# A change to a kernel

A Trainium2 kernel in raw Bass. Each change is traced through the code before it is run; then its result is given, and at the end why.

## The inputs

From the reference program:

~~~python
D_MODEL = 1024
BATCH = 1
SEQ = 1024
DEPTH = 2
DEC_BATCH = 8
DEC_SEQ = 4
PAST_LEN = 2048
PAGE_SIZE = 128
N_PAIRS = DEPTH // 2
N_META = 16
H_A = 4
DK_A = 128
DV_A = 128
H_B = 4
DK_B = 128
DV_B = 128
H_C = 4
DC = 64
H_D = 4
DH_D = 128
H_I = 4
D_IDX = 64
TOPK_MAX = 256
D_FF = 2816
CONV_W = 3
ROPE_THETA = 500000.0
ROT_FRAC = 4
CHUNK = 64
QBLK = 128
EPS = 1e-6
REC_COLS = (H_A * DK_A, H_A * DK_A, H_A * DV_A, H_A * DV_A, H_B * DK_B, H_B * DK_B, H_B * DV_B, H_B * DV_B, 2 * H_B)
ATT_COLS = (H_C * 2 * DC, H_C * 2 * DC, H_C * 2 * DC, H_D * DH_D, DH_D, DH_D, H_I * D_IDX, D_IDX, H_I)
REC_OUT = H_A * DV_A + H_B * DV_B
ATT_OUT = H_C * 2 * DC + H_D * DH_D
kernel_name = 'hybrid_hgrn2_mlstm_diffattn_dsa_step'
~~~

The reference program's inputs, by name, type and shape:

~~~text
x_prompt: float32 [1, 1024, 1024]
x_sample: float32 [8, 4, 1024]
state_hgrn: float32 [1, 8, 4, 128, 128]
state_mlstm_C: float32 [1, 8, 4, 128, 128]
state_mlstm_n: float32 [1, 8, 4, 128]
state_mlstm_m: float32 [1, 8, 4]
state_ffn_conv: float32 [2, 8, 2, 2816]
cache_diff_k: float32 [1, 160, 128, 4, 128]
cache_diff_v: float32 [1, 160, 128, 4, 128]
cache_dsa_k: float32 [1, 160, 128, 128]
cache_dsa_v: float32 [1, 160, 128, 128]
cache_idx_k: float32 [1, 160, 128, 64]
page_table: int32 [8, 16]
meta_tokens: float32 [16, 1024]
norm_gains: float32 [2, 4, 1024]
w_in_rec: float32 [1, 1024, 4104]
b_gates_rec: float32 [1, 2, 4]
lb_logits: float32 [2, 512]
g_norm_hgrn: float32 [1, 128]
g_norm_mlstm: float32 [1, 128]
w_out_rec: float32 [1, 1024, 1024]
w_in_att: float32 [1, 1024, 2628]
diff_lambda: float32 [1, 4, 64]
g_norm_diff: float32 [1, 128]
w_out_att: float32 [1, 1024, 1024]
w_ffn_up: float32 [2, 1024, 5632]
ffn_conv_w: float32 [2, 3, 2816]
ffn_conv_b: float32 [2, 2816]
w_ffn_down: float32 [2, 2816, 1024]
~~~

## The kernel

This version passes the check below. Parts that the changes do not touch are left out, as marked.

~~~python
import math
from contextlib import ExitStack
import numpy as np
import concourse.bass as bass
from concourse import mybir
P = 128
F32 = mybir.dt.float32
F32R = mybir.dt.float32r
U32 = mybir.dt.uint32
I32 = mybir.dt.int32
ACT = mybir.ActivationFunctionType
ALU = mybir.AluOpType
AX = mybir.AxisListType
D = 1024
KD = D // P
SEQ, N_META = 1024, 16
TP = SEQ + N_META
DB, DT = 8, 4
TS = DB * DT
# ... lines 20 to 22 left out
PTAIL = TP - (NT - 1) * P
# ... lines 24 to 30 left out
DC = 64
# ... lines 32 to 57 left out
def norm_rows(nc, tag, const, consts, x_in, gain, h_t, w_gates, gates):
    ident = const["ident"]
    with ExitStack() as ctx:
        def sb(name, shape):
            return ctx.enter_context(nc.sbuf_tensor(f"{tag}_{name}", shape, F32))
        used, sems = [], ExitStack()
        def sem(name):
            used.append(sems.enter_context(nc.semaphore(f"{tag}_{name}")))
            return used[-1]
# ... lines 67 to 73 left out
        ps_t = ctx.enter_context(nc.psum_tensor(f"{tag}_pst", [P, 2, KD, P], F32))
# ... lines 75 to 129 left out
        def _(act):
# ... lines 131 to 138 left out
            for m in range(NT):
# ... lines 140 to 147 left out
                nc.scalar.activation(xn[0:r, m % 2, :], xt[0:r, m % NX, :], ACT.Copy,
                                     scale=stat[0:r, m, 3:4]).then_inc(xn_done, 1)
# ... lines 150 to 175 left out
def load_first(sp, first, loaded):
    _, w_sb, w_dram = first
    sp.dma_start(w_sb[:], w_dram).then_inc(loaded, 16)
def split_first(nc, pool, first, loaded, high, split):
    w2, w_sb, _ = first
    pool.wait_ge(loaded, 16)
    nc.gpsimd.tensor_copy(w2[:, 0, :], w_sb[:]).then_inc(high, 1)
    pool.wait_ge(high, 1)
    nc.gpsimd.tensor_tensor(w2[:, 1, :], w_sb[:], w2[:, 0, :].bitcast(F32), ALU.subtract).then_inc(split, 1)
    pool.wait_ge(split, 1)
def project_add_norm(nc, tag, const, x_in, act_t, kb, w_dram, gain_post, x_out, gain_next, h_t, parts=False, depth=3,
                     first=None, up=None, ps_up=None):
    ident = const["ident"]
    with ExitStack() as ctx:
        def sb(name, shape, dt=F32):
            return ctx.enter_context(nc.sbuf_tensor(f"{tag}_{name}", shape, dt))
        used, sems = [], ExitStack()
        def sem(name):
            used.append(sems.enter_context(nc.semaphore(f"{tag}_{name}")))
            return used[-1]
# ... lines 196 to 210 left out
        if h_t is not None:
# ... lines 212 to 214 left out
            ps_t = ctx.enter_context(nc.psum_tensor(f"{tag}_pst", [P, KD, P], F32))
# ... lines 216 to 283 left out
        def _(pe):
            def first_up(two, c):
                t0, tw = CH[c]
                pe.wait_ge(up_split, two + 1)
# ... lines 288 to 329 left out
        def _(pool):
            clear_retired(pool)
            for s in range(STEPS):
# ... lines 333 to 338 left out
                nc.gpsimd.tensor_tensor(l2[:, s % depth, 1, 0:n], act_t(k, t0, n), l2[:, s % depth, 0, 0:n].bitcast(F32),
                                        ALU.subtract).then_inc(l_split, 1)
            if up:
                up_w, up_w2, _ = up
                for two in range(2):
                    pool.wait_ge(up_in, 16 * (two + 1))
                    nc.gpsimd.tensor_copy(up_w2[:, two, 0], up_w[:]).then_inc(up_high, 1)
                    pool.wait_ge(up_high, two + 1)
                    nc.gpsimd.tensor_tensor(up_w2[:, two, 1], up_w[:], up_w2[:, two, 0].bitcast(F32),
                                            ALU.subtract).then_inc(up_split, 1)
                pool.wait_ge(up_split, 2)
        @block.scalar
        def _(act):
            for s in range(END):
# ... lines 353 to 396 left out
                if m is not None:
# ... lines 398 to 401 left out
                    nc.scalar.activation(xn[0:r, m % 2, :], xt[0:r, m % NX, :], ACT.Copy,
                                         scale=stat[0:r, m, 7:8]).then_inc(xn_done, 1)
        @block.vector
        def _(dve):
            chain = [0]
            def link(ins):
                chain[0] += 1
                ins.then_inc(dve_chain, 1)
                dve.wait_ge(dve_chain, chain[0])
            for s in range(END):
                if E0 <= s < STEPS:
                    dve.wait_ge(w_high, s + 1 - E0)
                    nc.vector.tensor_tensor(w2[:, s % depth, 1, :], w_sb[s % 2][:], w2[:, s % depth, 0, :].bitcast(F32),
                                            ALU.subtract).then_inc(w_split, 1)
# ... lines 416 to 448 left out
                if m is not None:
# ... lines 450 to 453 left out
                    if not parts:
                        nc.vector.tensor_tensor(h_t[:, :, c], ps_t[:, :, 0:r], g, ALU.mult).then_inc(h_done, 1)
                        continue
                    nc.vector.tensor_tensor(whole[:, :, 0:r], ps_t[:, :, 0:r], g, ALU.mult).then_inc(h_done, 1)
                    dve.wait_ge(h_done, m + 1)
                    link(nc.vector.tensor_copy(h_t[:, 0, :, c], whole[:, :, 0:r]))
                    nc.vector.tensor_tensor(h_t[:, 1, :, c], whole[:, :, 0:r], h_t[:, 0, :, c].bitcast(F32),
                                            ALU.subtract).then_inc(h_parts, 1)
# ... lines 462 to 468 left out
def gate_rows(nc, const, consts, gates, b_gates, m0, lb_logits, rows, cols, lb, one_lb, m_out):
    ident = const["ident"]
    with ExitStack() as ctx:
        def sb(name, shape, dt=F32):
            return ctx.enter_context(nc.sbuf_tensor(f"g_{name}", shape, dt))
        used, sems = [], ExitStack()
        def sem(name):
            used.append(sems.enter_context(nc.semaphore(f"g_{name}")))
            return used[-1]
# ... lines 478 to 493 left out
        loaded, f_out, abs_done, ln_done = (sem(x) for x in ("loaded", "f_out", "abs_done", "ln_done"))
# ... lines 495 to 506 left out
        def _(sp):
            for dst, src in ((m0s[:], m0), (lg[:], lb_logits)):
                sp.dma_start(dst, src).then_inc(loaded, 16)
            with nc.allow_non_contiguous_dma(reason="eight gate biases"):
                sp.dma_start(bg[:], b_gates.rearrange("(two h) -> h two", two=2)).then_inc(loaded, 16)
# ... lines 512 to 528 left out
        def _(act):
            act.wait_ge(loaded, 48)
# ... lines 531 to 535 left out
            nc.scalar.activation(lgx[:, 1:3, :], lg[:], ACT.Exp).then_inc(lb_exp, 1)
            act.wait_ge(abs_done, 1)
            nc.scalar.activation(te[:], ta[:], ACT.Exp, scale=-1.0).then_inc(achain, 1)
# ... lines 539 to 541 left out
            nc.scalar.activation(rows[:, 1, :], mp[:], ACT.Exp).then_inc(rows_exp, 1)
            act.wait_ge(cols_ready, 2)
            nc.scalar.activation(cs[:, 1, :], cs[:, 1, :], ACT.Exp).then_inc(achain, 1)
            nc.scalar.activation(cs[:, 2, :], mr[:], ACT.Exp, scale=-1.0).then_inc(achain, 1)
# ... lines 546 to 548 left out
        def _(dve):
            n = [0]
            def link(ins):
                n[0] += 1
                ins.then_inc(chain_s, 1)
                dve.wait_ge(chain_s, n[0])
            dve.wait_ge(loaded, 48)
# ... lines 556 to 558 left out
            nc.vector.tensor_tensor(lg[:], lg[:], lgx[:, 0, :].unsqueeze(1).to_broadcast([P, 2, H]), ALU.subtract).then_inc(lb_sub, 1)
# ... lines 560 to 577 left out
            nc.vector.tensor_tensor(rows[:, 0, :], br[:], mr[:], ALU.subtract).then_inc(cols_ready, 1)
# ... lines 579 to 602 left out
def recurrent_mixers(nc, const, h_t, mix_t, w_units, states_a, states_b, rows, cols, lb, one_lb,
                     g_norms, new_a, new_b):
    ident = const["ident"]
    with ExitStack() as ctx:
        def sb(name, shape, dt=F32):
            return ctx.enter_context(nc.sbuf_tensor(f"r_{name}", shape, dt))
        def psum(name, shape):
            return ctx.enter_context(nc.psum_tensor(f"r_{name}", shape, F32))
        used, sems = [], ExitStack()
        def sem(name):
            used.append(sems.enter_context(nc.semaphore(f"r_{name}")))
            return used[-1]
# ... lines 615 to 639 left out
        ps_t = psum("pst", [P, 4, P])
        ps_u = psum("psu", [P, 512])
        ps_o = psum("pso", [P, 512])
# ... lines 643 to 862 left out
        def _(act):
            n = [0]
            def link(ins):
                n[0] += 1
                ins.then_inc(achain, 1)
                act.wait_ge(achain, n[0])
            scale = float(P) ** -0.5
            def evacuate(u, i):
# ... lines 871 to 876 left out
                if i < 6:
# ... lines 878 to 880 left out
                    nc.scalar.activation(dst, ps_p[:, g % 2, 0:tw], ACT.Copy, scale=s).then_inc(proj_free, 1)
# ... lines 882 to 890 left out
            for u in range(NU):
# ... lines 892 to 895 left out
                if u < H:
                    link(nc.scalar.activation(k, k, ACT.Sigmoid))
                    nc.scalar.activation(sq[:], g, ACT.Sigmoid).then_inc(acts, 1)
                    nc.scalar.activation(b_t[:], k, ACT.Ln, bias=lb[:, u:u + 1], scale=one_lb[:, u:u + 1]).then_inc(lf_ready, 1)
                else:
                    nc.scalar.activation(sq[:], g, ACT.Sigmoid).then_inc(acts, 1)
                for i in range(NG):
                    if u + 1 < NU and (i >= 2 or u == 0):
                        evacuate(u + 1, i)
                    if u < H:
                        if i == 1:
                            act.wait_ge(b_ready, u + 1)
                            nc.scalar.activation(e1[:], b_t[:], ACT.Exp).then_inc(e1_ready, 1)
                        if 2 <= i < 2 + LEVELS:
# ... lines 910 to 912 left out
                            nc.scalar.activation(dd[:, lv % 2, 0:w], dd[:, lv % 2, 0:w], ACT.Exp).then_inc(e_ready, 1)
                        if i == 9:
                            act.wait_ge(wm_ready, u + 1)
                            nc.scalar.activation(dd[:, 1, :], dd[:, 1, :], ACT.Exp).then_inc(w_ready, 1)
# ... lines 917 to 929 left out
                    if i == 11:
                        for gi, (m0, nn) in enumerate(groups):
                            act.wait_ge(kt_done, KG * u + gi + 1)
                            r = rows_of(m0)
                            if u < H:
                                nc.scalar.activation(kh[0:r, m0:m0 + nn, :], ps_t[0:r, 0:nn, :], ACT.Copy).then_inc(kt_used, 1)
                            else:
                                for j in range(nn):
                                    e = nc.scalar.activation(kh[0:r, m0 + j, :], ps_t[0:r, j, :], ACT.Copy,
                                                             scale=cols[0:r, m0 + j, 1, h:h + 1])
                                e.then_inc(kt_used, 1)
                    if i == NG - 1:
# ... lines 942 to 959 left out
                        for gi, (m0, nn) in enumerate(groups):
                            act.wait_ge(yt_done, KG * u + gi + 1)
                            r = rows_of(m0)
                            nc.scalar.activation(mix_t[:, u, m0 * P:m0 * P + (nn - 1) * P + r].rearrange("p (m t) -> p m t", t=r),
                                                 ps_t[:, 0:nn, 0:r], ACT.Copy).then_inc(yt_used, 1)
        @block.vector
        def _(dve):
            n = [0]
            def link(ins):
                n[0] += 1
                ins.then_inc(dchain, 1)
                dve.wait_ge(dchain, n[0])
# ... lines 972 to 981 left out
            def differences(u, lv):
# ... lines 983 to 987 left out
                nc.vector.tensor_tensor(dr, right, mid, ALU.subtract).then_inc(d_ready, 1)
# ... lines 989 to 1014 left out
            for u in range(NU):
# ... lines 1016 to 1025 left out
                if u < H:
# ... lines 1027 to 1045 left out
                    nc.vector.tensor_tensor(d2[:, TP:T].rearrange("p (b t) -> p b t", t=DT),
                                            b_t[:, TP + DT - 1:T:DT].unsqueeze(2).to_broadcast([P, DB, DT]),
                                            b_t[:, TP:T].rearrange("p (b t) -> p b t", t=DT), ALU.subtract).then_inc(wm_ready, 1)
# ... lines 1049 to 1126 left out
def ffn_up(nc, tag, h2, a_t, w_up, conv, conv_state, conv_out, w_sb, w2, first, ps):
    with ExitStack() as ctx:
        def sb(name, shape, dt=F32):
            return ctx.enter_context(nc.sbuf_tensor(f"{tag}_{name}", shape, dt))
        used, sems = [], ExitStack()
        def sem(name):
            used.append(sems.enter_context(nc.semaphore(f"{tag}_{name}")))
            return used[-1]
# ... lines 1135 to 1171 left out
        def _(pe):
            def one(j, first):
                for two in range(2):
                    for c, (t0, tw) in enumerate(CH):
                        if c == 0 and not first:
                            pe.wait_ge(split_done, 2 * j + two - 1)
# ... lines 1178 to 1189 left out
        def _(pool):
# ... lines 1191 to 1194 left out
            def split(u, two, free):
                pool.wait_ge(w_in, 16 * u - 16)
                pool.wait_ge(prod_done, free)
                nc.gpsimd.tensor_tensor(w2[:, two, 0], w_sb[:], one[:].unsqueeze(1).to_broadcast([P, KD, P]), ALU.mult).then_inc(high_done, 1)
                pool.wait_ge(high_done, u - 1)
                nc.gpsimd.tensor_tensor(w2[:, two, 1], w_sb[:], w2[:, two, 0].bitcast(F32), ALU.subtract).then_inc(split_done, 1)
# ... lines 1201 to 1278 left out
LAM_INIT = 0.8 - 0.6 * math.exp(-0.3)
KL = LAST
def att_project(nc, const, consts, tables, h_t, w_att, w_att_i, q_all, kc_t, v_c, kd_t, v_d, qi_t, ki_t, w_i, outs):
    ident = const["ident"]
    rope = const["rope"]
    with ExitStack() as ctx:
        def sb(name, shape, dt=F32):
            return ctx.enter_context(nc.sbuf_tensor(f"p_{name}", shape, dt))
        used, sems = [], ExitStack()
        def sem(name):
            used.append(sems.enter_context(nc.semaphore(f"p_{name}")))
            return used[-1]
        NR, NP_ = 4, 4
        NS = 5
# ... lines 1293 to 1299 left out
        ps_t = ctx.enter_context(nc.psum_tensor("p_pst", [P, 4, 4, P], F32))
        w_in = [sem(f"w_in{i}") for i in range(NS)]
# ... lines 1302 to 1390 left out
        def _(act):
            def place(n):
# ... lines 1393 to 1399 left out
                if g in (0, 3):
                    dst, scale = (q_all[:, 0:H, c], DC ** -0.5) if g == 0 else (q_all[:, H:2 * H, c], float(P) ** -0.5)
# ... lines 1402 to 1410 left out
            def load(q):
# ... lines 1412 to 1414 left out
                for c0, src in w_from(g, k):
                    act.dma_start(w_sb[:, q % NS, c0:c0 + src.shape[-1]], src).then_inc(w_in[q % NS], 16)
            def high_parts(g):
                for q in range(g * KD, (g + 1) * KD):
                    k = q % KD
                    act.wait_ge(w_in[q % NS], w_count(q))
                    if g:
                        act.wait_ge(*((w_used, (KD - 1) * (g - 1) + k + 1) if k < KD - 1 else (prod, NT * g)))
                    nc.scalar.activation(w2[:, k, 0, 0:cols(g)], w_sb[:, q % NS, 0:cols(g)], ACT.Copy).then_inc(w_high, 1)
# ... lines 1424 to 1447 left out
        def _(dve):
            cnt = [0]
            def link(ins):
                cnt[0] += 1
                ins.then_inc(chain, 1)
                dve.wait_ge(chain, cnt[0])
            def rests(g):
                for q in range(g * KD, (g + 1) * KD):
                    dve.wait_ge(w_high, q + 1)
                    nc.vector.tensor_tensor(w2[:, q % KD, 1, 0:cols(g)], w_sb[:, q % NS, 0:cols(g)],
                                            w2[:, q % KD, 0, 0:cols(g)].bitcast(F32), ALU.subtract).then_inc(w_split, 1)
            def h_rest(n):
# ... lines 1460 to 1462 left out
                nc.vector.tensor_tensor(h2[:, n % 2, 1, :, 0:r], h_t[:, :, m * P:m * P + r],
                                        h2[:, n % 2, 0, :, 0:r].bitcast(F32), ALU.subtract).then_inc(h_split, 1)
# ... lines 1465 to 1498 left out
RW = 1072
# ... lines 1500 to 1504 left out
APART = 2.0 ** 24
NEXT_UP = 1.01 * 2.0 ** -24
PER = {"ik": 8, "ck": 2, "cv": 2, "dk": 4, "dv": 4}
def attention(nc, const, a, new, q_all, kc_t, v_c, kd_t, v_d, qi_t, ki_t, w_i, neg_lam):
    ident, neg = const["ident"], const["neg_future"]
    o_t = q_all
    with ExitStack() as ctx:
        def sb(name, shape, dt=F32):
            return ctx.enter_context(nc.sbuf_tensor(f"a_{name}", shape, dt))
        used, sems = [], ExitStack()
        def sem(name):
            used.append(sems.enter_context(nc.semaphore(f"a_{name}")))
            return used[-1]
        le = sb("le", [P, 4])
        gd = sb("gd", [P, P])
        NS = 4
        p_sb = sb("p", [P, NS, RW])
# ... lines 1522 to 1534 left out
        indexed_tiles = [m for m in range(NT) if indexed(m)]
# ... lines 1536 to 1543 left out
        earlier = sb("earlier", [P, P])
# ... lines 1545 to 1550 left out
        spread_b = sb("spread_b", [PTAIL, 4, 32], mybir.dt.bfloat16)
        ident_b = sb("ident_b", [P, P], mybir.dt.bfloat16)
        neg_b = sb("neg_b", [P, P], mybir.dt.bfloat16)
        mask_sb = {m: score_sb[:, score_at[m]:score_at[m] + width(m)].bitcast(mybir.dt.bfloat16) for m in indexed_tiles}
# ... lines 1555 to 1558 left out
        stat = sb("stat", [P, NS, 8])
# ... lines 1560 to 1563 left out
        lamp = osq[:, 0:2].rearrange("p a (b d) -> p (a b) d", d=DC)
        lt = osq[:, 2].rearrange("p (a d) -> p a d", d=DC)
# ... lines 1566 to 1571 left out
        half_c = sb("half_c", [P, 2])
# ... lines 1573 to 1577 left out
        o_s = p_sb[0:TS, 0, 0:1024].rearrange("t (k e) -> t k e", k=2)
        a_ts = qi_t[:].rearrange("p a t -> p (a t)")[:, RW:RW + 5 * P].rearrange("p (b r) -> p b r", r=P)
        qx, qdx, qix = new["qx"], new["qdx"], new["qix"]
        ps_s = ctx.enter_context(nc.psum_tensor("a_pss", [P, 4 * 512], F32))
        ps_t = ctx.enter_context(nc.psum_tensor("a_pst", [P, 2, 4, P], F32))
        ps_o = ctx.enter_context(nc.psum_tensor("a_pso", [P, 2, 512], F32))
        loaded, lam_sum, lam_exp, chain = (sem(x) for x in ("loaded", "lam_sum", "lam_exp", "chain"))
        s_done, max_done, exp_done, relu_done, relu_used, picked = (
            sem(x) for x in ("s_done", "max_done", "exp_done", "relu_done", "relu_used", "picked"))
        mixed, turned, placed, o_done, o_read, osq_done, ovar, ostd, normed = (
            sem(x) for x in ("mixed", "turned", "placed", "o_done", "o_read", "osq_done", "ovar", "ostd", "normed"))
        t_in, w_ps, wsel_ready, sc_out, s_picked, smax_done, sexp_done = (
            sem(x) for x in ("t_in", "w_ps", "wsel_ready", "sc_out", "s_picked", "smax_done", "sexp_done"))
        scopied, sweight, sv_done, so_read, sel_done, sel_read = (
            sem(x) for x in ("scopied", "sweight", "sv_done", "so_read", "sel_done", "sel_read"))
        sosq_done, sovar, sostd, snormed, so_turned, so_placed = (
# ... lines 1594 to 1600 stand in the diff
        stages = [("c", 0), ("c", 1), ("d", 0), ("d", 1)]
        def quarters(s):
            return 8 if stages[s][0] == "c" else 4
        parts = [(s, q) for s in range(4) for q in range(quarters(s))]
        part_no = {x: n for n, x in enumerate(parts)}
        loads = [("ik", 2 * c + g, 0, j) for c in range(2) for g in range(2) for j in range(4)]
        for s, (kind, g) in enumerate(stages):
# ... lines 1608 to 1614 left out
        last_of = {x: steps.index((x[0], heads(*x)[-1])) for x in groups}
# ... lines 1616 to 1629 left out
        sparse = steps.index((2, 4))
# ... lines 1631 to 1640 left out
        def o_buf(m, part):
            if stacked(m):
                return o_x[:, part:part + 1, :]
            return o_sb[:, whole.index((m, part)) % 2]
        def o_sums(m):
            return (osq_x, ost_x) if stacked(m) else (osq, ost)
        units, softmaxes, relus = [], [], []
        for m in indexed_tiles:
            for h in range(H):
                relus.append(len(units))
                units.append(("index", m, h, 0))
# ... lines 1652 to 1654 left out
        def add_head(m, hd):
            for c in range(2 if hd < 4 else 1):
                softmaxes.append(len(units))
                units.append(("diff", m, hd, c) if hd < 4 else ("dsa", m, hd - 4, 0))
        for i in range(len(steps)):
# ... lines 1660 to 1664 left out
            if i in INDEX_AT:
                for g in range(2):
                    units.append(("sidx", g, INDEX_AT[i], 0))
            if i in SUM_AT:
                units.append(("ssum", SUM_AT[i], 0, 0))
            if i in SCORE_AT:
                units.append(("part",) + SCORE_AT[i] + (0,))
            if ahead and fills(i):
                add_head(*steps[i + 1])
        u_no = {u: n for n, u in enumerate(units)}
        k_no = {u: n for n, u in enumerate(softmaxes)}
        r_no = {u: n for n, u in enumerate(relus)}
        def span(n):
            kind, m = units[n][:2]
            if kind in ("index", "diff", "dsa"):
                return width(m)
            if kind == "ssum":
                return SW
            if kind == "sidx":
                return 1024 + KL * units[n][2]
            return piece(*units[n][1:3])[2]
        def piece(s, q):
# ... lines 1687 to 1693 stand in the diff
            return [u_no[("diff", m, hd, c)] for c in range(2)] if hd < 4 else [u_no[("dsa", m, hd - 4, 0)]]
        def nblocks(m):
            return -(-width(m) // P)
        turn_list, outs = [], []
        for i in range(len(steps) + 1):
            if i:
# ... lines 1700 to 1702 left out
            if i in TURN_AT:
                s, q = TURN_AT[i]
                turn_list.append(("part", s, q, PAST // quarters(s) // P))
                if q == quarters(s) - 1:
                    turn_list.append(("tail", s, 0, 1))
# ... lines 1708 to 1722 left out
        def slot(m, hd, c=0):
            return k_no[u_no[("diff", m, hd, c) if hd < 4 else ("dsa", m, hd - 4, 0)]] % NS
# ... lines 1725 to 1746 left out
        def _(sp):
            sp.dma_start(tbl[:], a["pages"]).then_inc(t_in, 16)
            sp.dma_start(osq[:, 0:2].rearrange("p a b -> p (a b)"), a["diff_lambda"].partition_broadcast(P)).then_inc(loaded, 16)
            sp.dma_start(gd[:], a["g_diff"].partition_broadcast(P)).then_inc(loaded, 16)
# ... lines 1751 to 1756 left out
        def _(pe):
            def consumed(n):
                if n < 0:
                    return
                kind = units[n][0]
                if n in k_no:
                    pe.wait_ge(exp_done, k_no[n] + 1)
                elif n in r_no:
                    pe.wait_ge(relu_done, r_no[n] + 1)
                elif kind == "sidx":
                    pe.wait_ge(srelu_done, 2 * units[n][2] + units[n][1] + 1)
                elif kind == "ssum":
                    pe.wait_ge(sc_out, units[n][1] + 1)
                else:
                    pe.wait_ge(scopied, part_no[units[n][1:3]] + 1)
# ... lines 1772 to 1775 left out
            def scores(n):
                kind, m, h, c = units[n]
                r, w, o = irows(m), width(m), region(n)
                q = slice(first(m), first(m) + r)
                region_free(n)
                if stacked(m) and kind != "index":
                    stacked_scores(n)
                    return
                mask = kind == "dsa" and indexed(m)
# ... lines 1785 to 1791 stand in the diff
                        lhs, rhs = q_all[c * DC:(c + 1) * DC, h, q], kc_t[c * DC:(c + 1) * DC, h, k]
                    else:
                        p = slice((h % 2) * 64, (h % 2) * 64 + 64)
                        lhs, rhs = qi_t[p, h // 2, q], ki_t[p, k]
                    diag = k0 == d0
                    mm = pe.matmul(out, lhs, rhs, start=True, stop=not (mask or diag))
                    if mask or diag:
                        bias = mask_sb[m][0:r, k] if mask else neg_b[0:r, 0:kw]
                        mm = pe.matmul(out, ident_b[0:r, 0:r], bias, start=False, stop=True)
                mm.then_inc(s_done, 1)
            def stacked_scores(n):
                kind, m, _, c = units[n]
                w, o, q = width(m), region(n), slice(first(m), first(m) + 32)
                for k0 in range(0, w, 512):
                    k = slice(k0, min(k0 + 512, w))
                    biased = kind == "dsa" or k0 == first(m)
                    if biased:
                        bias = mask_sb[m][0:PTAIL, k] if kind == "dsa" else neg_b[0:PTAIL, 0:w - k0]
                        pe.matmul(ps_s[:, o + k0:o + k.stop], spread_b[:].rearrange("t h r -> t (h r)"), bias,
                                  start=True, stop=False, skip_group_check=True)
                    for h in range(4):
# ... lines 1813 to 1816 left out
                        mm = pe.matmul(ps_s[32 * h:32 * h + 32, o + k0:o + k.stop], lhs, rhs,
                                       start=not biased, stop=True, skip_group_check=biased)
                mm.then_inc(s_done, 1)
            def map_scores(m, h):
                r, w, q = P, width(m), slice(first(m), first(m) + P)
# ... lines 1822 to 1825 left out
                cuts = [(k0, min(512, d0 - k0)) for k0 in range(0, d0, 512)] + [(d0, w - d0)]
                for k0, kw in cuts:
                    for c, n in enumerate(both):
                        d = slice(c * DC, (c + 1) * DC)
                        pe.matmul(ps_s[0:r, region(n) + k0:region(n) + k0 + kw], q_all[d, h, q], kc_t[d, h, k0:k0 + kw],
                                  start=True, stop=k0 < d0)
                for n in both:
                    pe.matmul(ps_s[0:r, region(n) + d0:region(n) + w], ident_b[0:r, 0:r], neg_b[0:r, 0:w - d0],
# ... lines 1834 to 1872 left out
            def part_scores(n):
# ... lines 1874 to 1887 left out
                elif last:
                    tail = slice(o + 256, o + 256 + KL)
# ... lines 1890 to 1910 left out
            def head_out(m, hd):
                r, j = P, head_no[(m, hd)]
                pe.wait_ge(mixed, j + 1)
                for b0 in range(0, nblocks(m), 4):
# ... lines 1915 to 1917 left out
                    for b in range(b0, min(b0 + 4, nblocks(m))):
                        kw = min(P, width(m) - b * P)
                        x = pe.transpose(ps_t[0:kw, t % 2, b - b0, 0:r], p_sb[0:r, slot(m, hd), b * P:b * P + kw], ident[0:r, 0:r])
                    x.then_inc(turned, 1)
            def values(m, hd):
# ... lines 1923 to 1925 left out
                for b in range(nblocks(m)):
                    kw = min(P, width(m) - b * P)
# ... lines 1928 to 1946 left out
            def part_values(s, q):
# ... lines 1948 to 1950 left out
                pe.wait_ge(placed, t_no[("tail", s, 0) if last else ("part", s, q)] + 1)
# ... lines 1952 to 1981 left out
            pe.wait_ge(bf_ready, 1)
# ... lines 1983 to 2020 left out
            consumed(len(units) - 2)
            consumed(len(units) - 1)
            for i, o in enumerate((os_c, os_d)):
                for h in range(H):
                    for g in range(2):
                        src = o[:, g, h * P:(h + 1) * P] if i == 0 else o[:, g, :]
                        mm = pe.matmul(ps_s[0:TS, i * 512 + h * P:i * 512 + (h + 1) * P],
                                       (sel_c if i == 0 else const["sel"])[:, g, h, :], src, start=(g == 0), stop=(g == 1))
            mm.then_inc(sel_done, 1)
            pe.wait_ge(snormed, 1)
            pe.wait_ge(placed, len(turn_list))
            for i in range(8):
                x = pe.transpose(ps_t[:, i // 4, i % 4, 0:TS], o_s[:, i // 4, (i % 4) * P:(i % 4 + 1) * P], ident[0:TS, 0:TS])
# ... lines 2034 to 2048 stand in the diff
                act.wait_ge(s_done, n + 1)
                if c:
                    act.wait_ge(s_done, u_no[("ssum", 0, 0, 0)] + 1)
                nc.scalar.activation((p_s, p_s2)[g][:, 0:w], ps_s[:, o:o + w], ACT.Relu, scale=64 ** -0.5).then_inc(srelu_done, 1)
            def softmax(n):
                kind, m, h, c = units[n]
# ... lines 2055 to 2059 left out
                if k >= NS:
                    old = units[softmaxes[k - NS]]
                    hd = old[2] + (4 if old[0] == "dsa" else 0)
                    act.wait_ge(turned, last_turn(old[1], hd) + 1)
                nc.scalar.activation(p_sb[0:r, k % NS, 0:w], ps_s[0:r, o:o + w], ACT.Exp, bias=stat[0:r, k % NS, 1:2],
                                     accum_out=stat[0:r, k % NS, 2:3]).then_inc(exp_done, 1)
            def part_copy(n):
                _, s, q, _ = units[n]
# ... lines 2068 to 2071 left out
                else:
                    act.wait_ge(turned, t_no[("tail", s - 1, 0)] + 1)
                nc.scalar.activation((p_s, p_s2)[half][:, c0:c0 + w], ps_s[:, region(n):region(n) + w], ACT.Copy).then_inc(scopied, 1)
            def part_softmax(s):
                act.wait_ge(smax_done, s + 1)
                for half, w in ((0, 1024), (1, RW)):
                    x = (p_s, p_s2)[half][:, 0:w]
                    nc.scalar.activation(x, x, ACT.Exp, bias=sst[:, s, 8:9],
                                         accum_out=sst[:, s, 9 + half:10 + half]).then_inc(sexp_done, 1)
            def head_out(m, hd):
# ... lines 2082 to 2084 left out
                for b0 in range(0, nblocks(m), 4):
# ... lines 2086 to 2088 left out
                    kw = min(P, width(m) - b0 * P)
                    nc.scalar.activation(a_t[0:kw, j % 2, b0:b0 + n, 0:r], ps_t[0:kw, t % 2, 0:n, 0:r], ACT.Copy).then_inc(placed, 1)
            def values(m, hd):
                n, part = out_no[(m, hd)], hd // 4
                act.wait_ge(o_done, n + 1)
                if hd % 4 == 0 and not stacked(m) and whole.index((m, part)) >= 2:
                    mo, po = whole[whole.index((m, part)) - 2]
                    act.wait_ge(turned, t_no[(mo, "out", po)] + 1)
                nc.scalar.activation(o_buf(m, part)[:, hd % 4, :], ps_o[:, 1, 0:P], ACT.Copy,
                                     scale=stat[:, slot(m, hd), 3:4]).then_inc(o_read, 1)
            def part_place(s, q):
                n = part_no[(s, q)]
                for what, i, b0, nb, kw in (("part", q, 0, PAST // quarters(s) // P, P), ("tail", 0, 4, 1, KL))[0:1 + (q == quarters(s) - 1)]:
# ... lines 2102 to 2105 left out
                    nc.scalar.activation(a_ts[0:kw, b0:b0 + nb, :], ps_t[0:kw, t % 2, 0:nb, :], ACT.Copy).then_inc(placed, 1)
            def part_out(s):
# ... lines 2108 to 2111 left out
                nc.scalar.activation(dst, ps_o[:, 0, 0:dst.shape[-1]], ACT.Copy, scale=sst[:, s, 11:12]).then_inc(so_read, 1)
            def outputs(m, part):
# ... lines 2114 to 2116 left out
                src = ps_t[:, t % 2, 0, :].rearrange("p (h r) -> p h r", r=32) if stacked(m) else ps_t[:, t % 2]
                nc.scalar.activation(o_t[:, 4 * part:4 * part + 4, first(m):first(m) + r], src[:, :, 0:r],
                                     ACT.Copy).then_inc(placed, 1)
            def count_below(k):
                act.wait_ge(minus_ready, k)
                for x, i in enumerate(by_act):
                    m = indexed_tiles[i]
                    if x or k > 1:
                        act.wait_ge(act_counted, len(by_act) * (k - 1) + x)
                    r, w = irows(m), width(m)
                    nc.scalar.activation(run[0:r, 0:w].bitcast(mybir.dt.bfloat16), score_sb[0:r, score_at[m]:score_at[m] + w], ACT.Sign,
                                         scale=APART, bias=minus[0:r, 0, i:i + 1],
# ... lines 2129 to 2134 stand in the diff
                        softmax(n)
                if i:
                    head_out(*steps[i - 1])
                if 0 < i < len(BITS):
                    count_below(i)
                if i < len(steps) and steps[i][1] >= 4:
                    for n in head_units(*steps[i]):
# ... lines 2142 to 2169 left out
            nc.scalar.activation(o_s, ps_s[0:TS, 0:1024].rearrange("p (k e) -> p k e", k=2), ACT.Copy).then_inc(sel_read, 1)
# ... lines 2171 to 2174 left out
            act.wait_ge(so_turned, 1)
            nc.scalar.activation(o_t[:, :, TP:T], ps_t[:, :, :, 0:TS].rearrange("p a b t -> p (a b) t"), ACT.Copy).then_inc(so_placed, 1)
            act.wait_ge(so_placed, 1)
        @block.vector
        def _(dve):
            cnt = [0]
            def link(ins):
# ... lines 2182 to 2197 stand in the diff
                link(nc.vector.memset(enough[:, i:i + 1], 2 * TOPK - 1.0 - width(indexed_tiles[i])))
            link(nc.vector.tensor_copy(ident_b[:], ident[:]))
            link(nc.vector.tensor_copy(spread_b[:], ident[0:PTAIL, 0:32].unsqueeze(1).to_broadcast([PTAIL, 4, 32])))
            nc.vector.tensor_copy(neg_b[:], neg[:]).then_inc(bf_ready, 1)
            dve.wait_ge(bf_ready, 1)
            link(nc.vector.memset(earlier[:], 0.0))
            for q in range(1, 4):
                x, y = (slice(32 * i, 32 * i + 32) for i in (q - 1, q))
# ... lines 2206 to 2213 left out
            link(nc.vector.tensor_tensor(wrow[:], ps_o[:, 0, 0:2 * H].rearrange("p (g h) -> p g h", g=2),
                                         const["hot"][:].unsqueeze(1).to_broadcast([P, 2, H]), ALU.mult))
            link(nc.vector.tensor_reduce(wr1[:], wrow[:], AX.X, ALU.add))
            nc.vector.tensor_tensor(wsel[:], const["sel_sum"][:], wr1[:].unsqueeze(2).to_broadcast([P, 2, TS]), ALU.mult).then_inc(wsel_ready, 1)
            def index_sum(m):
                r, w = irows(m), width(m)
                out = score_sb[0:r, score_at[m]:score_at[m] + w]
                for h in range(H):
                    i = r_no[u_no[("index", m, h, 0)]]
                    dve.wait_ge(relu_done, i + 1)
                    wh = w_i[0:r, tiles[m], h:h + 1]
                    if h == 0:
                        x = nc.vector.tensor_scalar(out, p_sb[0:r, i % NS, 0:w], wh, None, ALU.mult)
                    else:
                        x = nc.vector.scalar_tensor_tensor(out=out, in0=p_sb[0:r, i % NS, 0:w], scalar=wh,
# ... lines 2229 to 2233 left out
            def sample_sum(c):
# ... lines 2235 to 2237 left out
                p = slice(64 * c, 64 * c + 64)
                x = nc.vector.tensor_copy(sc[p, 0:512], ps_s[p, o:o + 512])
# ... lines 2240 to 2320 left out
            def maximum(n):
                kind, m, h, c = units[n]
# ... lines 2323 to 2325 left out
                if k >= NS:
                    old = units[softmaxes[k - NS]]
                    dve.wait_ge(o_read, out_no[(old[1], old[2] + (4 if old[0] == "dsa" else 0))] + 1)
                nc.vector.tensor_reduce(stat[0:r, k % NS, 1:2], ps_s[0:r, o:o + w], AX.X, ALU.max, negate=True).then_inc(max_done, 1)
            def mix(m, hd):
                r, w, j = P, width(m), head_no[(m, hd)]
                k = k_no[u_no[("diff", m, hd, 0) if hd < 4 else ("dsa", m, hd - 4, 0)]]
                s0 = stat[0:r, k % NS]
# ... lines 2334 to 2338 left out
                s1 = stat[0:r, (k + 1) % NS]
# ... lines 2340 to 2342 left out
                link(nc.vector.scalar_tensor_tensor(out=s1[:, 5:6], in0=s1[:, 3:4], scalar=s0[:, 2:3], in1=neg_lam[0:r, :],
                                                    op0=ALU.mult, op1=ALU.mult))
                nc.vector.scalar_tensor_tensor(out=p_sb[0:r, k % NS, 0:w], in0=p_sb[0:r, (k + 1) % NS, 0:w],
                                               scalar=s1[:, 5:6], in1=p_sb[0:r, k % NS, 0:w],
                                               op0=ALU.mult, op1=ALU.add).then_inc(mixed, 1)
                dve.wait_ge(mixed, j + 1)
            def part_maximum(s, q):
                half, c0, w = piece(s, q)
                dve.wait_ge(scopied, part_no[(s, q)] + 1)
                link(nc.vector.tensor_reduce(sst[:, s, q:q + 1], (p_s, p_s2)[half][:, c0:c0 + w], AX.X, ALU.max))
                if q == quarters(s) - 1:
                    nc.vector.tensor_reduce(sst[:, s, 8:9], sst[:, s, 0:quarters(s)], AX.X, ALU.max, negate=True).then_inc(smax_done, 1)
                    dve.wait_ge(smax_done, s + 1)
            def part_weight(s):
                dve.wait_ge(sexp_done, 2 * s + 2)
                link(nc.vector.tensor_tensor(sst[:, s, 12:13], sst[:, s, 9:10], sst[:, s, 10:11], ALU.add))
                weight = sst[:, s, 11:12]
                x = nc.vector.reciprocal(weight, sst[:, s, 12:13])
                if stages[s][0] == "c":
                    link(x)
                    x = nc.vector.tensor_tensor(weight, weight, half_c[:, 0:1], ALU.mult)
                x.then_inc(sweight, 1)
# ... lines 2365 to 2370 stand in the diff
                    for n in head_units(m, hd):
                        maximum(n)
                k = i - SAMPLE_FROM
                if 0 < k <= len(BITS):
                    sample_step(k - 1)
                if 0 <= k < len(BITS):
                    sample_count(k)
# ... lines 2378 to 2395 left out
                if i - 2 in diff_end:
# ... lines 2397 to 2399 left out
                    link(nc.vector.tensor_reduce(sums[:, 0, :], squares[:], AX.X, ALU.add))
                    nc.vector.tensor_scalar(sums[:, 1, :], sums[:, 0, :], 1.0 / P, EPS, ALU.mult, ALU.add).then_inc(ovar, 1)
                if i - 4 in diff_end:
# ... lines 2403 to 2408 left out
                    nc.vector.tensor_tensor(o, o, gd[:].unsqueeze(1).to_broadcast([P, nh, P]), ALU.mult).then_inc(normed, 1)
                    dve.wait_ge(normed, x + 1)
            dve.wait_ge(sosq_done, 1)
            link(nc.vector.tensor_reduce(ost[0:TS, 0, :], osq[0:TS], AX.X, ALU.add))
# ... lines 2413 to 2417 left out
            nc.vector.tensor_tensor(o, o, gd[0:TS, :].unsqueeze(1).to_broadcast([TS, H, P]), ALU.mult).then_inc(snormed, 1)
# ... lines 2419 to 2464 left out
def attention_mixer(nc, sb, const_tiles, const, a, h_mem, h_t, q_all):
    with ExitStack() as st:
# ... lines 2467 to 2472 left out
        neg_lam = t("neg_lam", [P, 1])
# ... lines 2474 to 2488 left out
def build(nc, a):
    x_mid = nc.dram_tensor("x_mid", (T, D), F32, kind="Internal").ap()
    with ExitStack() as ctx:
        def sb(stack, name, shape, dtype=F32, side=None):
            return stack.enter_context(nc.sbuf_tensor(name, shape, dtype, side=side))
# ... lines 2494 to 2496 left out
        const, consts = const_tiles(ctx, ["ident"])
# ... lines 2498 to 2553 left out
def shape_tables():
# ... lines 2555 to 2557 left out
    for lv in range(LEVELS):
# ... lines 2559 to 2561 left out
    tail = np.concatenate([np.zeros(PTAIL, int), 1 + np.arange(TS) // DT])
# ... lines 2563 to 2679 left out
~~~

## The check

Each version is built for the chip and then run in the instruction-level simulator with its race detector on. The run must end, and the outputs must be finite and agree with the reference within bounds. A version can fail by a data race, a semaphore race, a deadlock, NaN or inf, wrong values, a read of memory that it has not written, or a refusal by the build. The simulator fills memory that was never written with NaN and refuses most reads of bytes that still belong to an earlier tile.

## Change 1, to the kernel above

~~~diff
--- before.py
+++ after.py
@@ -1594,7 +1594,7 @@
             sem(x) for x in ("sosq_done", "sovar", "sostd", "snormed", "so_turned", "so_placed"))
         srelu_done, scount, stotal, same_ready, total_read = (sem(x) for x in ("srelu_done", "scount", "stotal", "same_ready", "total_read"))
         minus_ready, act_counted = sem("minus_ready"), sem("act_counted")
-        bf_ready = sem("bf_ready")
+        bf_ready, relu_near = sem("bf_ready"), sem("relu_near")
         slot_in = [sem(f"slot_in{i}") for i in range(RC)]
         ctx.callback(retire, sems, used)
         block = ctx.enter_context(nc.Block())
@@ -1687,7 +1687,9 @@
             w = PAST // quarters(s)
             return q * w // 1024, q * w % 1024, w + KL * (q == quarters(s) - 1)
         def wide(n):
-            return span(n) > 1024
+            return span(n) > 1024 and units[n][0] != "index"
+        def tail(n):
+            return ps_t[0:PTAIL, r_no[n] % 2, 0, 0:PTAIL]
         def region(n):
             return 0 if wide(n) else (n % 2) * 1024
         def head_units(m, hd):
@@ -1785,7 +1787,7 @@
                 d0 = w if mask or kind == "index" else first(m)
                 cuts = [(k0, min(512, d0 - k0)) for k0 in range(0, d0, 512)] + ([(d0, w - d0)] if d0 < w else [])
                 for k0, kw in cuts:
-                    out, k = ps_s[0:r, o + k0:o + k0 + kw], slice(k0, k0 + kw)
+                    out, k = ps_s[0:r, o + k0:o + k0 + kw] if k0 < 1024 else tail(n), slice(k0, k0 + kw)
                     if kind == "dsa":
                         lhs, rhs = q_all[:, 4 + h, q], kd_t[:, k]
                     elif kind == "diff":
@@ -2034,15 +2036,19 @@
             x.then_inc(so_turned, 1)
         @block.scalar
         def _(act):
-            act.wait_ge(lam_sum, 1)
-            nc.scalar.activation(le[:, 2:4], le[:, 0:2], ACT.Exp).then_inc(lam_exp, 1)
             def index(n):
                 m = units[n][1]
                 r, o, w, i = irows(m), region(n), width(m), r_no[n]
                 act.wait_ge(s_done, n + 1)
                 if i >= NS:
                     act.wait_ge(relu_used, i - NS + 1)
-                nc.scalar.activation(p_sb[0:r, i % NS, 0:w], ps_s[0:r, o:o + w], ACT.Relu, scale=64 ** -0.5).then_inc(relu_done, 1)
+                near = min(w, 1024)
+                x = nc.scalar.activation(p_sb[0:r, i % NS, 0:near], ps_s[0:r, o:o + near], ACT.Relu, scale=64 ** -0.5)
+                if near < w:
+                    x.then_inc(relu_near, 1)
+                    x = nc.scalar.activation(p_sb[0:r, i % NS, near:w], tail(n), ACT.Relu, scale=64 ** -0.5)
+                    act.wait_ge(relu_near, i + 1)
+                x.then_inc(relu_done, 1)
             def sample_index(n):
                 _, g, c, _ = units[n]
                 o, w = region(n), span(n)
@@ -2129,6 +2135,8 @@
                                          accum_out=count[0:r, 0, i:i + 1]).then_inc(act_counted, 1)
             for n in relus:
                 index(n)
+            act.wait_ge(lam_sum, 1)
+            nc.scalar.activation(le[:, 2:4], le[:, 0:2], ACT.Exp).then_inc(lam_exp, 1)
             for i in range(len(steps) + 1):
                 if i < len(steps) and steps[i][1] < 4:
                     for n in head_units(*steps[i]):
@@ -2182,16 +2190,13 @@
                 cnt[0] += 1
                 ins.then_inc(chain, 1)
                 dve.wait_ge(chain, cnt[0])
-            dve.wait_ge(loaded, 32)
-            lv = lamp.rearrange("p (two qk) d -> p two qk d", two=2)
-            link(nc.vector.tensor_tensor(lt, lv[:, :, 0, :], lv[:, :, 1, :], ALU.mult))
-            nc.vector.tensor_reduce(le[:, 0:2], lt, AX.X, ALU.add).then_inc(lam_sum, 1)
-            dve.wait_ge(lam_exp, 1)
-            link(nc.vector.tensor_tensor(neg_lam[:], le[:, 3:4], le[:, 2:3], ALU.subtract))
-            link(nc.vector.tensor_scalar(neg_lam[:], neg_lam[:], LAM_INIT, None, ALU.subtract))
-            link(nc.vector.tensor_scalar(gd[:], gd[:], 1.0 - LAM_INIT, None, ALU.mult))
-            link(nc.vector.tensor_scalar(half_c[:, 1:2], const["second_half"][:], neg_lam[:], None, ALU.mult))
-            link(nc.vector.tensor_tensor(half_c[:, 0:1], half_c[:, 1:2], const["first_half"][:], ALU.add))
+            def lambda_parts():
+                dve.wait_ge(lam_exp, 1)
+                link(nc.vector.tensor_tensor(neg_lam[:], le[:, 3:4], le[:, 2:3], ALU.subtract))
+                link(nc.vector.tensor_scalar(neg_lam[:], neg_lam[:], LAM_INIT, None, ALU.subtract))
+                link(nc.vector.tensor_scalar(gd[:], gd[:], 1.0 - LAM_INIT, None, ALU.mult))
+                link(nc.vector.tensor_scalar(half_c[:, 1:2], const["second_half"][:], neg_lam[:], None, ALU.mult))
+                link(nc.vector.tensor_tensor(half_c[:, 0:1], half_c[:, 1:2], const["first_half"][:], ALU.add))
             link(nc.vector.memset(one[:], 1.0))
             link(nc.vector.memset(enough[:], TOPK - 0.5))
             for i in by_act:
@@ -2365,6 +2370,12 @@
                 dve.wait_ge(sweight, s + 1)
             for m in indexed_tiles:
                 index_sum(m)
+                if m == indexed_tiles[0]:
+                    dve.wait_ge(loaded, 32)
+                    lv = lamp.rearrange("p (two qk) d -> p two qk d", two=2)
+                    link(nc.vector.tensor_tensor(lt, lv[:, :, 0, :], lv[:, :, 1, :], ALU.mult))
+                    nc.vector.tensor_reduce(le[:, 0:2], lt, AX.X, ALU.add).then_inc(lam_sum, 1)
+            lambda_parts()
             for i in range(len(steps) + 8):
                 if i < len(steps):
                     m, hd = steps[i]
~~~

### Trace

1. The hunks, in order.
 - Semaphores: `relu_near` is added beside `bf_ready`.
 - `wide(n)` no longer counts "index" units. `tail(n)` names `ps_t[0:PTAIL, r_no[n] % 2, 0, 0:PTAIL]`.
 - PE `scores`: a cut with `k0` of 1024 or more goes to `tail(n)` instead of `ps_s`.
 - ACT: the lambda exponential (`lam_sum`, `le`, `lam_exp`) leaves the top. `index(n)` becomes one or two activations, with `relu_near` and `relu_done`.
 - ACT: the exponential returns after the `relus` loop.
 - DVE: the lambda head leaves the top, and its second part becomes `lambda_parts()`.
 - DVE: the products and `lam_sum` come after the first `index_sum`, and `lambda_parts()` after the last.

2. Shapes of the split. TP = 1024 + 16 = 1040, so the last of nine tiles gives PTAIL = 1040 - 1024 = 16. An index unit of width 1040 has `d0 = w`, with cuts (0,512), (512,512), (1024,16). The first two write `ps_s` at `o` and `o+512`, one bank each. The third writes `tail(n)`, 16 partitions by 16 columns. The left operand selects `irows(m)` queries, 16 for the tail tile, and the right one 16 keys, so the shapes agree. `ps_t` is [P, 2, 4, P] F32: its second index steps 4*128*4 = 2048 bytes, one bank. Each output stays in one bank. The ACT source is 16x16 and its target `p_sb[0:r, i % NS, 1024:1040]` is 16 columns inside RW = 1072.

3. Could another unit fall into `tail(n)` with a wrong shape? Unstacked diff and dsa units have width at most 1024, and stacked ones return through `stacked_scores`. Other index units never reach `k0 = 1024`. `part_scores` has its own local `tail = slice(...)`, which does not rebind the outer function seen by `scores`. This closes.

4. Accumulation flags. For an index unit neither `mask` nor `diag` holds, because `kind` is not "dsa" and `d0 = w`, so each cut is one matmul with `start=True, stop=True`. The start clears the bits over the bank and quadrant. No open group is seen in that `ps_t` bank while index units run.

5. Regions in `ps_s`. Index units now take columns 0..1023 for even n and 1024..2047 for odd n: banks 0-1 and 2-3. Unit 0 and unit 1 no longer overlap. Unit 2 reuses banks 0-1 and must follow ACT's reading of unit 0. `region_free` is left out, but `consumed(n)` waits `relu_done >= r_no[n] + 1`, and it is what frees a region. Adjacent units are in different banks, so PE writing n+1 while ACT reads n makes no collision.

6. Does the same wait free the tail bank? Index units begin the list, so n and `r_no` have one parity. `tail(0)` is bank 0, `tail(1)` bank 1, `tail(2)` bank 0. The wait for unit n-2 covers it only if `relu_done` comes from the activation that reads the tail. In `index`, `x` is rebound to the second activation before `x.then_inc(relu_done, 1)`. The increment therefore fires at completion of the tail read, and the bank is free.

7. Does `relu_done` also cover the near part? The first activation increments `relu_near`. The second is issued, and only then comes `act.wait_ge(relu_near, i + 1)`. The wait stands behind the second activation, so it does not hold that one back. DVE waits only on `relu_done` and reads `p_sb[0:r, i % NS, 0:w]`, both parts. The Trainium skill's PSUM page says ScalarE's queue is strict FIFO and engine-attached updates fire at completion. FIFO service executes the near activation before the tail one; completion order across two ScalarE instructions is not stated in so many words. The kernel's `kh` loop shows the detector's stance: several activations, then `e.then_inc(kt_used, 1)` on the last alone. The two new activations write disjoint columns and neither reads the other's output. A race here is a small residual possibility.

8. The count in `act.wait_ge(relu_near, i + 1)`. `relu_near` rises only for units with `near < w`, four of them (H = 4). If the tail tile is first in `indexed_tiles`, i = 0,1,2,3 and the counts are 1,2,3,4, met exactly. If it came last of, for example, seven tiles, i would be 24 and the count 1, and ACT would wait for ever. Which is it? `indexed_tiles` runs over positions m in `range(NT)`, and `w_i[0:r, tiles[m], h:h + 1]` maps a position to a tile. So m is not the tile number, and an order other than ascending is in use. The definition of `tiles` stands in left-out lines. A longest-first order puts the tail tile at position 0 and fits `i + 1`. This is the largest open point; nothing printed contradicts that order.

9. Later users of `ps_t`. With the tail tile first, the tail reads are units 0 to 3. PE must see `relu_done` for unit 3 before unit 5 in the next tile. Head transposes come after `mixed`, which follows softmax, which ACT issues after the whole `relus` loop. `w_ps` feeds `ps_o`, not `ps_t`, at the `wrow` read. Unit 0 is the first printed writer of `ps_t`. Any page transpose in the left-out prologue cannot be checked.

10. Slots of `p_sb`. Unit i = 4 takes slot 0 and waits `relu_used >= 1`, before either activation. Units 0 to 3 fill slots 0 to 3 unwaited. `index_sum` for the first tile consumes all four, so ACT can continue. The split does not alter this.

11. The lambda move as a cycle? DVE finishes `index_sum` of the first tile, waits `loaded >= 32` (two DMAs of 16 from SP), forms `lt` and `le[:, 0:2]`, and increments `lam_sum`. None of it waits for ACT. DVE continues with the other tiles. ACT completes all relus, finds `lam_sum` at 1, writes `le[:, 2:4]` and increments `lam_exp`. DVE waits `lam_exp` only after its last `index_sum`, which needs only relus that ACT issued earlier. No cycle.

12. Data of the lambda move. `lamp` and `lt` lie in `osq[:, 0:2]` and `osq[:, 2]`. `lamp` is loaded by SP before, and both are used as output-square scratch only at later steps. `link` orders `lt` before the reduction. The readers of `neg_lam` (`mix`), `half_c` (`part_weight`) and `gd` (output norm) all stand in or after the step loop, behind `lambda_parts()`. Each write in `lambda_parts` is linked. The removed `loaded` wait at the top goes with reads of `lamp` and `gd`; the `memset` and `ident_b` copies need neither. Since the new `loaded` wait precedes `lambda_parts`, `gd` is covered.

13. Weighing. Banks, shapes, slot reuse and the moved block close. The riskiest new access is PE's rewrite of `tail(n)`, closed by `x.then_inc(relu_done, 1)` on the tail reader together with `consumed`. The remaining danger is a hang at `act.wait_ge(relu_near, i + 1)` if the tail tile is not first; `tiles[m]` makes a longest-first order plausible. The near-part ordering is a lesser danger. The forecast is that the version passes.

Verdict before the run: it passes the check (chance of passing: 77 in 100).

### Result

The version passed the check. It also gave the right result on a Trainium2 chip.

## Why change 1 passed

A near version failed with a data race:

~~~text
PsumBankConflict: PSUM bank conflict (core 0): DVE READ(a_pso) and the earlier PE WRITE(a_pso) both use PSUM bank 6, partitions 0-31, and nothing orders them: the earlier instruction is PE instruction #8284 and engine DVE is only synchronized with PE instructions through #8281.
Prior Instruction I-23559 :  PE Matmult out=[dt.float32@a_pso_set+256:[[1024, 16], [1, 16]]] in=[dt.float32@ki_t_set+1024:[[1072, 64], [1, 16]], dt.float32@qi_t_set+1024:[[2144, 64], [1, 16]]] start_tensor_calc=True stop_tensor_calc=True tile_size=(64, 32) tile_position=(0, 0)  update:S[a_s_done]++1
[cut]
~~~

From that version to this one:

~~~diff
--- before.py
+++ after.py
@@ -1690,5 +1690,5 @@
             return span(n) > 1024 and units[n][0] != "index"
         def tail(n):
-            return ps_o[0:PTAIL, r_no[n] % 2, 256:256 + PTAIL]
+            return ps_t[0:PTAIL, r_no[n] % 2, 0, 0:PTAIL]
         def region(n):
             return 0 if wide(n) else (n % 2) * 1024
~~~

The most exposed new access is the 16 by 16 tail that each wide index unit writes outside `ps_s`. `tail(n)` puts it at `ps_t[0:PTAIL, r_no[n] % 2, 0, 0:PTAIL]`, and no printed access before the index units touches `ps_t`.

The near version put it at `ps_o[0:PTAIL, r_no[n] % 2, 256:256 + PTAIL]`. Its message names I-23559, a PE write at `a_pso_set+256` from `qi_t` and `ki_t`, against a DVE read of `a_pso`, both in bank 6. DVE is synchronized only through PE #8281, while the write is #8284. The read is likely the `wrow` product from `ps_o[:, 0, 0:2 * H]`, which stands before `index_sum`. Columns 0 to 7 and 256 to 271 do not overlap, but the Trainium skill's PSUM page makes bank and quadrant the unit of collision. That rule decides the case, and the message agrees.

Reuse within `ps_t` is held by `x.then_inc(relu_done, 1)` on the tail's own reader and by `consumed`, which waits for `relu_done` before a region is written again. Later transposes into `ps_t` from `p_sb` follow softmax, which ACT issues after all relus.

The trace in hindsight. The forecast was right. Steps 6 and 9 decided it: step 6 ties the bank's release to the activation that reads the tail, and step 9 notes that "`w_ps` feeds `ps_o`, not `ps_t`", the fact on which the near version turns. One sentence of step 11 is false as written: "None of it waits for ACT" covers the first tile's `index_sum`, which waits on `relu_done` from ACT. The conclusion of no cycle stands, because ACT issues those relus before its own wait on `lam_sum`.

Step 8 rested on the left-out definition of `tiles`. With four `relu_near` increments, `act.wait_ge(relu_near, i + 1)` can be met only if the wide units are i = 0 to 3, so the pass shows that the tail tile comes first. Steps 5 and 9 relied on the left-out `region_free` and prologue, and no conflict appeared there. The completion doubt of step 7 raised no report; the simulator's pass does not settle that order for the chip.

To carry over. When a small matmul output moves into a spare part of another PSUM tensor, list every earlier and later access of that bank and quadrant by another engine or from another row tile, on any columns, and find the wait, drain or barrier that orders each one with the new write.
